# A change to a kernel

A Trainium2 kernel in raw Bass. Each change is traced through the code before it is run; then its result is given, and at the end why.

## The inputs

From the reference program:

~~~python
D_MODEL = 1024
BATCH = 1
SEQ = 128
DEPTH = 1
DEC_BATCH = 1
DEC_SEQ = 512
PAST_LEN = 128
F32 = jnp.float32
GRID_W = 64
EPS = 1e-6
FNET_W = 256
FNET_GROUPS = 4
LRU_W = 256
LRU_BLOCKS = 4
LRU_CONV = 4
LRU_C = 8.0
SC_W = 256
SC_CONV = 3
MLA_HEADS = 8
Q_LORA = 384
KV_LORA = 256
NOPE = 64
ROPE = 32
V_DIM = 64
QK_DIM = NOPE + ROPE
MLA_OUT = MLA_HEADS * V_DIM
N_FREQ = ROPE // 4
ROPE_BASE = 10000.0
ATTN_SCALE = QK_DIM ** -0.5
Q_BLOCK = 128
N_BRANCH = 4
IN_WIDTHS = (FNET_W, LRU_W, LRU_W, SC_W, SC_W, SC_W, Q_LORA, KV_LORA, ROPE)
D_IN = FNET_W + 2 * LRU_W + 3 * SC_W + Q_LORA + KV_LORA + ROPE
N_GROUPS = 4
EXP_PER_GROUP = 8
N_EXPERTS = N_GROUPS * EXP_PER_GROUP
TOP_K = 2
D_EXPERT = 256
kernel_name = 'hybrid_diffusion_prefix_trunk_step'
~~~

The reference program's inputs, by name, type and shape:

~~~text
x_prompt: float32 [1, 128, 1024]
x_sample: float32 [1, 512, 1024]
cache_ckv: float32 [1, 1, 128, 256]
cache_krope: float32 [1, 1, 128, 32]
state_rglru: float32 [1, 1, 2, 256]
c: float32 [1, 1024]
c_ctx: float32 [1024]
norm1_g: float32 [1, 1024]
norm2_g: float32 [1, 1024]
w_ada: float32 [1, 1024, 6144]
b_ada: float32 [1, 6144]
w_in: float32 [1, 1024, 2208]
lru_conv: float32 [1, 4, 256]
lru_wa: float32 [1, 2, 4, 64, 64]
lru_ba: float32 [1, 2, 256]
lru_wx: float32 [1, 2, 4, 64, 64]
lru_bx: float32 [1, 2, 256]
lru_lam: float32 [1, 2, 256]
sc_conv: float32 [1, 3, 256]
g_qa: float32 [1, 384]
w_qb: float32 [1, 384, 8, 96]
g_kva: float32 [1, 256]
w_kvb: float32 [1, 256, 8, 128]
g_qn: float32 [1, 96]
g_kn: float32 [1, 96]
w_pf: float32 [1, 256, 1024]
w_pl: float32 [1, 256, 1024]
w_ps: float32 [1, 256, 1024]
w_pm: float32 [1, 512, 1024]
w_gate: float32 [1, 1024, 4096]
w_out: float32 [1, 1024, 1024]
w_gr: float32 [1, 1024, 4]
b_gr: float32 [1, 4]
w_er: float32 [1, 1024, 32]
b_er: float32 [1, 32]
w1: float32 [1, 32, 1024, 256]
w3: float32 [1, 32, 1024, 256]
w2: float32 [1, 32, 256, 1024]
~~~

## The kernel

This version passes the check below. Parts that the changes do not touch are left out, as marked.

~~~python
from contextlib import ExitStack
import numpy as np
import concourse.bass as bass
from concourse import mybir
P = 128
D = 1024
KD = D // P
NLAT = 512
NCTX = 128
NT = NLAT + NCTX
TT = NT // P
LT = NLAT // P
# ... lines 13 to 15 left out
H = 8
NOPE, ROPE, VD = 64, 32, 64
QK = NOPE + ROPE
# ... lines 19 to 21 left out
QKV = QL + KVL + ROPE
# ... lines 23 to 25 left out
ADA = 6 * D // P
# ... lines 27 to 45 left out
RING = 4096
EW = KD * 2 * FE + 2 * D
# ... lines 48 to 53 left out
def columns(parts):
    at, where = 0, {}
    for name, width in parts:
        where[name] = (at, at + width)
        at += width
    return where, at
# ... lines 60 to 65 left out
TINY, NTINY = columns([("ss1", TT), ("ss2", TT), ("ssq", 2 * TT), ("sskr", KT), ("rs", 16), ("mhalf", 10),
# ... lines 67 to 77 left out
FRONT += [("vk0", 2), ("vk1", 2), ("kt0", 1), ("vk2", 2), ("kt1", 1), ("vk3", 2), ("kt2", 1), ("vk4", 2), ("kt3", 1),
          ("vk5", 2), ("kt4", 1), ("q0", 1), ("kt5", 1), ("q1", 1), ("qt0", 1), ("q2", 1), ("qt1", 1), ("q3", 1),
          ("qt2", 1), ("q4", 1), ("qt3", 1), ("qt4", 1)]
JOB = {n: i for i, (n, _) in enumerate(FRONT)}
def filled_count(name):
    return JOB[name] + 1
def drained_count(n):
    return sum(d for i, (_, d) in enumerate(FRONT[:n + 1]) if i % 4 == n % 4)
# ... lines 86 to 93 stand in the diff
UNITS = [(2 * p + j, t) for p in range(H // 2) for t in range(TT) for j in range(2)]
PER_PAIR = 2 * TT
# ... lines 96 to 101 stand in the diff
        def sb(name, n, dt=F32):
            return ctx.enter_context(nc.sbuf_tensor(name, [P, n], dt))
        def sem(name):
            return ctx.enter_context(nc.semaphore(name))
        def view(t, at, *shape):
            v = t[:, at:at + int(np.prod(shape))]
            if len(shape) == 1:
                return v
            names = "abcd"[:len(shape)]
            return v.rearrange(f"p ({' '.join(names)}) -> p {' '.join(names)}",
                               **{x: s for x, s in zip(names[1:], shape[1:])})
        psum = ctx.enter_context(nc.psum_tensor("psum", [P, 4, 1024], F32))
        r_w = sb("r_w", 2 * RING)
        xg = view(r_w, EW, 2, D)
        r_h = sb("r_h", KD * NT)
        h1T = view(r_h, 0, KD, NT)
        x1 = view(r_h, 0, TT, D)
        r_a = sb("r_a", H * KEYS)
        xtok = view(r_a, 0, TT, D)
        kT = view(r_a, 0, H, KEYS)
        r_bv = sb("r_bv", KD * NT + 5 * QKV)
        r_b, r_v = r_bv[:, 0:KD * NT], r_bv[:, KD * NT:KD * NT + 5 * QKV]
        adarow = view(r_b, 0, 4 * D)
        qT = view(r_b, 0, H, NT)
        merged = view(r_b, 0, KD, NT)
        h2T = view(r_b, 0, KD, NT)
        y_sb = view(r_bv, EW, 2, D)
# ... lines 129 to 136 left out
        probT = [view(r, 0, 2, LT, NT) for r in (r_w, r_c)]
        probT_ctx = [view(r, PT, 2, NCTX) for r in (r_w, r_c)]
        inv_all = view(r_c, PT + 2 * NCTX, NT)
        r_t = sb("r_t", 2 * H * QK)
        r_sq = sqbuf = sb("sqbuf", H * QK)
        uf = view(r_t, 0, 2, NT)
        tokbuf = view(r_t, 0, 2, H, QK)
        hT = view(r_t, 0, 2, 2, P)
        part_hot = view(r_t, 0, 2 * TT, P)
        gate_e = view(r_t, 2 * FE, 2, FE)
        prob = [r_t[:, 0:NT], r_t[:, NT:2 * NT], r_sq[:, 0:NT]]
        x_hT_sb = view(r_t, 4 * FE, 2, C)
        x_gate = view(r_t, 4 * FE + 2 * C, FE)
        sqx = view(r_v, 0, D)
        qkv_tok = view(r_v, 0, TT, QKV)
        v_sb = view(r_v, 0, KT, H * VD)
        h2_early = view(r_v, 0, H2_EARLY, D)
# ... lines 154 to 161 left out
        r_ys = sb("r_ys", 6 * NT + 4 * D)
        wring = [r_w[:, 0:RING], r_w[:, RING:2 * RING], r_a[:, 0:RING], r_ys[:, 0:RING]]
        r_y, r_s = r_ys[:, 0:6 * NT], r_ys[:, 6 * NT:6 * NT + 4 * D]
        yf = view(r_y, 0, 2, NT)
        yl = view(r_y, 2 * NT, 2, NT)
        ys = view(r_y, 4 * NT, 2, NT)
# ... lines 168 to 178 stand in the diff
        lruw = view(r_lru, 0, 8, P)
        h2 = [h2_early[:, t, :] for t in range(H2_EARLY)] + [view(r_ckv, 0, D), view(r_lru, 0, D)]
        wexp = [r_a[:, 0:EW], r_c[:, 0:EW], r_w[:, 0:EW], r_ys[:, 0:EW]]
        x_wexp = r_bv[:, 0:EW]
        x_rows = r_ys[:, EW:EW + D]
        yab = [view(r_w, t * 2 * D, 2, D) for t in range(4)] + [view(r_a, 0, 2, D)]
        col_hot = view(r_ys, EW, 2 * TT, TCOLS, 3)
        xgT = [view(r_ckv, 0, KD, P), view(r_lru, 0, KD, P)]
        x_xgT = view(r_ckv, D, KD, C)
# ... lines 188 to 204 left out
        R = {}
        at = 0
        for n, w in (("lg", TT * LOGITS), ("e4", TT * NG), ("q4", TT * NG), ("og", TT * NG), ("mul", TT * NE),
                     ("ein", TT * NE8), ("q8", TT * NE8), ("o1", TT * NE8), ("o2", TT * NE8), ("m1", TT * NE),
                     ("m2", TT * NE), ("msum", (2 * TT + 1) * NE), ("pre", TT * NE), ("t3", TT * NE), ("gmax", TT),
                     ("gw", TT), ("mm", TT), ("v1", TT), ("v2", TT), ("ed", TT), ("mul2", 2 * TT * NE), ("sl", 2 * TT), ("part", 2 * TT), ("n", NE), ("ovn", NE),
                     ("incl", NE), ("db", NE), ("one", NE), ("cmp", XCH * NE), ("xe", XCH), ("ge", 2 * TT * (TCOLS + 1)), ("hot", 2 * TT * TCOLS)):
            R[n] = (at, at + w)
            at += w
        assert at <= 5 * QKV
        def r(name):
            return r_v[:, R[name][0]:R[name][1]]
# ... lines 217 to 224 left out
        def tiny(name, i=0, n=None):
            lo, hi = TINY[name]
            return tinys[:, lo + i:(lo + i + n) if n else hi]
# ... lines 228 to 240 left out
        rows_d = nc.dram_tensor("rows_scratch", [8, D], F32, kind="Internal").ap()
        h2_d = nc.dram_tensor("h2_scratch", [NT, D], F32, kind="Internal").ap()
        table_d = nc.dram_tensor("table_scratch", [2 * (TCOLS - PAIRS), C, 3], I32, kind="Internal").ap()
        y_d = nc.dram_tensor("y_scratch", [2 * NT, D], F32, kind="Internal").ap()
# ... lines 245 to 251 stand in the diff
        s_asum = sem("modulation_summed")
        s_scond = sem("scond_ready")
        s_aact = sem("early_act")
# ... lines 255 to 269 left out
        s_yl = sem("yl_ready")
# ... lines 271 to 286 left out
        s_pT = sem("probT_ready")
        s_V = sem("pv_filled")
        s_ri = sem("sum_inverted")
# ... lines 290 to 298 stand in the diff
        s_wo = sem("wout_filled")
        s_x1 = sem("x1_ready")
        s_sq2 = sem("x1_squares")
# ... lines 302 to 350 left out
        def take(eng, name):
            eng.wait_ge(filled, filled_count(name))
# ... lines 353 to 363 left out
                return copy(probT[p % 2][:, h % 2, t, :], psum[:, 2, 0:NT])
            return copy(probT_ctx[p % 2][:, h % 2, :], psum[:, 2, 0:NCTX])
        def ring_wait(eng, name):
# ... lines 367 to 372 stand in the diff
                    with eng.If(o * XBLOCK < n_x):
                        with eng.Fori(0, XBLOCK) as i:
                            with eng.If(o * XBLOCK + i < n_x):
# ... lines 376 to 378 left out
        def _(sp):
            def load(name, dst, src):
                sp.dma_start(dst, src).then_inc(loaded[name], 16)
            def ring_free(name):
                slot, i = USE[name]
                if i:
                    before = RING_USES[slot][i - 1]
                    sp.wait_ge(filled, filled_count(LAST_JOB.get(before, before.replace("ada", "ar"))))
            def ring(name, src):
                ring_free(name)
                slot, _ = USE[name]
                sp.dma_start(wring[slot][:, 0:src.shape[1]], src).then_inc(ring_loaded[slot], 16)
            x_dram = a["x"].rearrange("(t p) d -> p t d", p=P)
            sp.sem_inc(x_go, 1)
# ... lines 393 to 403 left out
            sp.wait_ge(filled, filled_count(f"xt{KD - 1}"))
# ... lines 405 to 415 left out
            for i in range(8, ADA_CHUNKS):
                ring(f"ada{i}", a["w_ada"][i])
            ring("qkvA", a["w_qkv"][0])
# ... lines 419 to 429 stand in the diff
            sp.dma_start(out["krope"], kr_tok[:, LT, :]).then_inc(s_out, 16)
# ... lines 431 to 441 stand in the diff
            def load_w2(e):
                sp.dma_start(wexp[e % 4][:, W13:EW], a["w_e"][e, :, W13:EW]).then_inc(w2_loaded[e % 4], 16)
# ... lines 444 to 457 stand in the diff
                load(n, dst, rows_d[2 * i:2 * i + 2, :].partition_broadcast(P))
            for t in range(TT):
                sp.wait_ge(s_h2, t + 1)
# ... lines 461 to 471 left out
            def load_chunk(x):
                sp.wait_ge(x_go, x + 1)
                sp.wait_ge(s_over, 32)
                e = sp.value_load(xinfo[0:1, bass.ds(x, 1)], min_val=0, max_val=NE - 1)
                sp.dma_start(xtab[0:C, :], table_d[bass.ds(x, 1), :, :].rearrange("a p k -> (a p) k")) \
                    .then_inc(x_idx, 16)
                sp.dma_start(x_wexp, a["w_e"][bass.ds(e, 1), :, :].rearrange("a p n -> (a p) n")).then_inc(x_w, 16)
# ... lines 479 to 500 left out
        def _(pe):
            mm, flip = nc.tensor.matmul, nc.tensor.transpose
# ... lines 503 to 507 left out
            def both(o, w, x, **flags):
                mm(o[:, 0:NLAT], w, x[:, 0:NLAT], **flags)
                return mm(o[:, NLAT:NT], w, x[:, NLAT:NT], **flags)
            def modulation(ch):
                w = ring_wait(pe, f"ada{ch}").rearrange("p (k n) -> p k n", k=KD)
                o = begin(f"ar{ch}")
                for kk in range(2):
                    for j in range(4):
                        ins = mm(o[32 * j:32 * (j + 1), 0:512], scond32[:, 2 * j + kk, :], w[:, 2 * j + kk, :],
                                 start=(kk == 0), stop=(kk == 1))
                ins.then_inc(filled, 1)
            def modulation_T(name, chunks):
                o = begin(name)
                wait_drained(pe, *[f"ar{ch}" for ch in chunks])
                for i, ch in enumerate(chunks):
                    for m in range(4):
                        at = ch % 8 * 512 + m * P
                        ins = flip(o[:, (4 * i + m) * P:(4 * i + m + 1) * P], adarow[:, at:at + P], ident)
                ins.then_inc(filled, 1)
            def tokens_T(k):
# ... lines 528 to 530 left out
                ins.then_inc(filled, 1)
# ... lines 532 to 546 left out
            def wide_z(name):
# ... lines 548 to 552 left out
                ins.then_inc(filled, 1)
            def lru_gates(d, j):
                for x in range(2):
# ... lines 556 to 558 left out
                    both(o, lruw[:, (d * 2 + x) * 2 + j, :], xc[:, j, :], start=True, stop=True).then_inc(filled, 1)
# ... lines 560 to 584 left out
            for t in range(TT):
# ... lines 586 to 589 left out
                ins.then_inc(filled, 1)
# ... lines 591 to 594 left out
            for j in range(2):
# ... lines 596 to 603 left out
                ins.then_inc(filled, 1)
            def qkv(t):
# ... lines 606 to 611 left out
                ins.then_inc(filled, 1)
            def latents_T(t):
# ... lines 614 to 617 left out
                ins.then_inc(filled, 1)
# ... lines 619 to 628 left out
            flip(o[0:8 * KD, 0:P], rowsrc.rearrange("p i k -> p (i k)"), ident).then_inc(filled, 1)
            def keys_values(t):
# ... lines 631 to 634 left out
                w = ring_wait(pe, "wkv")[:, 0:2 * D].rearrange("p (k n) -> p k n", k=2)
                for k in range(2):
                    for n in range(2):
                        ins = mm(o[:, n * 512:(n + 1) * 512], ckvT[:, k, t * P:(t + 1) * P],
                                 w[:, k, n * 512:(n + 1) * 512], start=(k == 0), stop=(k == 1))
                ins.then_inc(filled, 1)
            def queries(t):
                o = begin(f"q{t}")
                w = ring_wait(pe, "wq")[:, 0:3 * H * QK].rearrange("p (k n) -> p k n", k=3)
                for k in range(3):
                    x = qcT[:, k, t * P:(t + 1) * P]
                    mm(o[:, 0:512], x, w[:, k, 0:512], start=(k == 0), stop=(k == 2))
                    ins = mm(o[:, 512:H * QK], x, w[:, k, 512:H * QK], start=(k == 0), stop=(k == 2))
                ins.then_inc(filled, 1)
            def heads_T(name, n):
# ... lines 650 to 653 left out
                ins.then_inc(filled, 1)
# ... lines 655 to 663 left out
            heads_T("qt4", KT + TT - 1)
            for s in range(4):
                pe.wait_ge(drained[s], LAST_IN_SLOT[s])
            def scores(i):
# ... lines 668 to 671 left out
                if t < LT:
                    mm(o[:, 0:NLAT], q, kT[0:QK, h, 0:NLAT], start=True, stop=True)
                    ins = mm(o[:, NLAT:NT], q, kT[0:QK, h, NT:KEYS], start=True, stop=True)
                else:
                    ins = mm(o[:, 0:NCTX], q, kT[0:QK, h, NLAT:NT], start=True, stop=True)
# ... lines 677 to 687 left out
            def values(p):
# ... lines 689 to 691 left out
                for j, kt in enumerate((0, 1, 2, 3, 5)):
                    for i in range(2):
                        at = (2 * p + i) * VD
                        mm(psum[i * VD:(i + 1) * VD, 3, 0:NLAT], v_sb[:, kt, at:at + VD],
                           probT[p % 2][:, i, :, j * P:(j + 1) * P], start=(j == 0), stop=(j == LT))
                for i in range(2):
                    at = (2 * p + i) * VD
                    ins = mm(psum[i * VD:(i + 1) * VD, 3, NLAT:NT], v_sb[:, LT, at:at + VD], probT_ctx[p % 2][:, i, :],
                             start=True, stop=True)
                ins.then_inc(s_V, 1)
            def inverse(p, taken):
                pe.wait_ge(s_ri, p + 1)
                pe.wait_ge(s_pT, taken)
                for t in range(TT):
                    for i in range(2):
                        w = rinv[:, p % 2, t, i:i + 1].broadcast_to([P, VD])
                        ins = mm(psum[i * VD:(i + 1) * VD, 2, t * P:(t + 1) * P], w, ident, start=True, stop=True)
# ... lines 709 to 717 left out
                    inverse(i // PER_PAIR - 1, i + 1)
            values(H // 2 - 1)
            inverse(H // 2 - 1, len(UNITS))
            pe.wait_ge(s_oTd, 4)
# ... lines 722 to 742 stand in the diff
                    for n in range(2):
                        ins = mm(psum[:, t % 2, n * 512:(n + 1) * 512], merged[:, k, t * P:(t + 1) * P],
                                 w[:, (k % 4) * D + n * 512:(k % 4) * D + (n + 1) * 512],
# ... lines 746 to 758 left out
            def logits(t):
                pe.wait_ge(s_htd, t + 1)
                for k in range(KD):
# ... lines 762 to 769 stand in the diff
                    ins = output_half(t, half)
                    if half:
                        ins.then_inc(s_wo, 1)
# ... lines 773 to 786 left out
            for back in range(TT, -1, -1):
                ins = mm(psum[:, 1, 0:(TT + 1) * NE], ones[:, :] if back else tri,
# ... lines 789 to 791 left out
            for j in range(2 * TT):
                ins = mm(psum[:, 1, 512:512 + 3 * TCOLS], part_hot[:, j, :], col_hot[:, j].rearrange("p c k -> p (c k)"),
# ... lines 794 to 799 left out
            def hidden(halves):
                for k in range(KD):
                    for lo, w, xT in halves:
                        ins = mm(psum[lo:lo + C, 1, 0:2 * FE], xT[:, k, :], w[:, k * 2 * FE:(k + 1) * 2 * FE],
# ... lines 804 to 809 left out
            def project(halves, y):
                for n in range(2):
                    for f in range(2):
                        for lo, w, hid in halves:
                            at = W13 + f * D + n * 512
                            ins = mm(y[lo:lo + C, n * 512:(n + 1) * 512], hid[:, f, :], w[:, at:at + 512],
# ... lines 816 to 821 left out
            for p in range(PAIRS):
# ... lines 823 to 839 left out
                if p:
                    continue
# ... lines 842 to 857 left out
        def _(act):
            step = stepper(act, act_step)
            A = nc.scalar.activation
            act.wait_ge(loaded["cond"], 16)
            A(scond, cond, ACT.Tanh, scale=0.5).then_inc(s_aact, 1)
            act.wait_ge(s_lam, 1)
            A(tiny("lr"), tiny("lm"), ACT.Exp, scale=-1.0).then_inc(s_aact, 1)
            act.wait_ge(loaded["x0"], 16)
            for t in range(TT):
# ... lines 867 to 870 left out
                A(sqx, xtok[:, t, :], ACT.Square, scale=D ** -0.5, accum_out=tiny("ss1", t, 1)).then_inc(s_sq1, 1)
# ... lines 872 to 874 left out
            def modulate(k):
                o = take(act, f"xt{k}")
                A(h1T[:, k, 0:NLAT], o[:, 0:NLAT], ACT.Identity, bias=ada[:, k, 0:1], scale=mod1[:, k, 0:1])
                A(h1T[:, k, NLAT:NT], o[:, NLAT:NT], ACT.Identity, bias=ada[:, k, 1:2],
                  scale=mod1[:, k, 1:2]).then_inc(drain(f"xt{k}"), 1)
# ... lines 880 to 889 left out
            def copy_z(n):
                o = take(act, n)
                kind, j = n[:-1], int(n[-1])
                if kind == "xl":
                    A(xl_pad[:, j, XLAT:XLAT + NLAT], o[:, 0:NLAT], ACT.Copy)
                    A(xl_pad[:, j, XCTX:XCTX + NCTX], o[:, NLAT:NT], ACT.Copy).then_inc(drain(n), 1)
# ... lines 896 to 900 left out
            def lru_act(n):
# ... lines 902 to 908 left out
                A(lt[:, 1, :], o[:, 0:NT], ACT.Tanh, bias=tiny("hb", 4 + n, 1), scale=0.5) \
                    .then_inc(drain(f"l{d}{j}i"), 1)
                wait_drained(act, f"l{d}{j}r")
                step(A(lt[:, 2, :], lt[:, 0, :], ACT.Exp, bias=tiny("nsp4", n, 1), scale=tiny("nsp4", n, 1)))
                A(lt[:, 0, :], lt[:, 0, :], ACT.Tanh, bias=tiny("sp4", n, 1), scale=tiny("sp4", n, 1))
                A(lt[:, 3, :], lt[:, 2, :], ACT.Square).then_inc(s_lact, 1)
            def lru_root(n):
                act.wait_ge(s_ldve, 3 * n + 1)
                A(lt[:, 3, :], lt[:, 3, :], ACT.Sqrt, scale=0.25).then_inc(s_lact, 1)
# ... lines 918 to 933 left out
            for j in range(2):
                act.wait_ge(s_gpoly, j + 1)
                A(yf[:, j, :], yf[:, j, :], ACT.Tanh, scale=GELU_C).then_inc(s_gtanh, 1)
# ... lines 937 to 948 left out
            for t in range(TT):
# ... lines 950 to 952 left out
                A(sqbuf[:, 0:QL], o[:, 0:QL], ACT.Square, scale=QL ** -0.5, accum_out=ssq[:, t, 0:1])
                A(sqbuf[:, QL:QL + KVL], o[:, QL:QL + KVL], ACT.Square, scale=KVL ** -0.5,
                  accum_out=ssq[:, t, 1:2]).then_inc(s_ssq, 1)
            def keys_act(t):
# ... lines 957 to 959 left out
                A(sqbuf[:, 0:H * NOPE], o[:, 0:H * NOPE], ACT.Square).then_inc(s_kss, 1)
                A(v_sb[:, t, :], o[:, 512:1024], ACT.Copy).then_inc(drain(f"vk{t}"), 1)
            def keys_T(t):
                o = take(act, f"kt{t}")
                A(kT[0:QK, :, t * P:(t + 1) * P], o[0:QK, :].rearrange("p (h n) -> p h n", h=H), ACT.Copy) \
                    .then_inc(drain(f"kt{t}"), 1)
            def queries_act(t):
                o = take(act, f"q{t}")
                act.wait_ge(s_krs, KT + t)
                A(sqbuf[:, :], o[:, 0:H * QK], ACT.Square).then_inc(s_kss, 1)
# ... lines 970 to 978 left out
            def exps(i):
# ... lines 980 to 986 left out
                A(prob[i % 3][:, 0:w], psum[:, i % 2, 0:w], ACT.Exp, bias=tiny("nmx", i % 2, 1),
                  accum_out=rsum[:, p % 2, t, h % 2:h % 2 + 1]).then_inc(s_prob, 1)
            def take_inverse(p):
# ... lines 990 to 992 left out
                A(inv_all, psum[:, 2, 0:NT], ACT.Copy).then_inc(s_bcd, 1)
            for i in range(2):
                exps(i)
            for i in range(len(UNITS)):
                if i % 2:
                    act.wait_ge(s_T, i + 1)
                    take_T(act, i, lambda o, x: A(o, x, ACT.Copy)).then_inc(s_pT, 1)
                if i + 2 < len(UNITS):
                    exps(i + 2)
# ... lines 1002 to 1013 stand in the diff
                    act.wait_ge(s_sq2, t)
                A(view(r_t, 0, D), x1[:, t, :], ACT.Square, scale=D ** -0.5,
                  accum_out=tiny("ss2", t, 1)).then_inc(s_sq2, 1)
            def take_h2T(t):
                act.wait_ge(s_ht, t + 1)
                A(h2T[:, :, t * P:(t + 1) * P], psum[:, 3, :].rearrange("p (k n) -> p k n", k=KD), ACT.Copy) \
# ... lines 1020 to 1028 left out
            A(r("e4"), r("e4"), ACT.Exp).then_inc(s_ract, 1)
            act.wait_ge(s_rexp, 2)
            A(r("ed"), r("ed"), ACT.Exp).then_inc(s_ract, 1)
            act.wait_ge(s_tab, 2)
            def take_pair_T(p):
                act.wait_ge(s_xT, p + 1)
                A(xgT[p % 2], psum[:, 0, :].rearrange("p (k n) -> p k n", k=KD), ACT.Copy).then_inc(s_xTd, 1)
            take_pair_T(0)
            for p in range(PAIRS):
                act.wait_ge(s_A, p + 1)
                A(gate_e[:, p % 2, :], psum[:, 1, 0:FE], ACT.Tanh, scale=0.5).then_inc(s_eth, 1)
# ... lines 1040 to 1044 left out
                A(y_sb[:, p % 2, 0:512], psum[:, 2 + p % 2, 0:512], ACT.Copy, scale=pair_w[:, p]).then_inc(s_ya, 1)
                if p:
                    continue
                act.wait_ge(s_slot, 1)
                n_x = act.value_load(xinfo[0:1, XCH:XCH + 1], min_val=0, max_val=XCH)
                def chunk(x):
                    act.wait_ge(x_T, x + 1)
                    A(x_xgT, psum[:, 0, :].rearrange("p (k n) -> p k n", k=KD)[:, :, 0:C], ACT.Copy) \
                        .then_inc(x_Td, 1)
                    act.wait_ge(x_A, x + 1)
                    A(x_gate[0:C, :], psum[0:C, 1, 0:FE], ACT.Tanh, scale=0.5).then_inc(x_th, 1)
                    act.wait_ge(x_Y, x + 1)
                    A(x_rows[0:C, :], psum[0:C, 3, :], ACT.Copy, scale=x_wt[0:C]).then_inc(x_yd, 1)
                overflow(act, n_x, chunk)
        @block.vector
        def _(dve):
# ... lines 1061 to 1105 left out
            def take_modulation(name, dst, bias):
# ... lines 1107 to 1109 left out
                v.tensor_tensor(dst, adasum.rearrange("p (g m) c -> p g m c", g=2), bias, ALU.add).then_inc(s_asum, 1)
# ... lines 1111 to 1127 left out
            def take_late(i):
                at = 16 + 8 * i
                take_modulation(f"ada_b{i}", ada[:, at:at + 8, :].rearrange("p (g m) c -> p g m c", g=2),
                                spread(col("b_ada", at, 8).rearrange("p (g m) -> p g m", g=2), 3, 2))
            def conv(src, width, taps, w, dst, lat, cx, done):
# ... lines 1133 to 1140 left out
                at = cx - lat
                v.scalar_tensor_tensor(out=dst[:, NLAT:NT], in0=src[:, at + k:at + k + NCTX], scalar=w(k),
                                       in1=convt[:, at:at + NCTX], op0=ALU.mult, op1=ALU.add).then_inc(done, 1)
# ... lines 1144 to 1161 left out
            def lru_dve(n):
# ... lines 1163 to 1171 left out
                if d == 0:
# ... lines 1173 to 1178 left out
                    dve.sem_inc(s_ldve, 1)
                else:
# ... lines 1181 to 1189 left out
                    dve.sem_inc(s_ldve, 1)
                    v.scalar_tensor_tensor(out=yl[:, j, :], in0=yl[:, j, :], scalar=0.5, in1=gl[:, j, :],
                                           op0=ALU.mult, op1=ALU.mult).then_inc(s_yl, 1)
# ... lines 1193 to 1251 left out
            dve.sem_inc(s_rowsT, 1)
            def keys_dve(t):
                o, b = take(dve, f"vk{t}"), t % 2
                if t >= 2:
                    dve.wait_ge(filled, filled_count(f"kt{t - 2}"))
# ... lines 1257 to 1259 left out
                step(v.tensor_reduce(rs[:, b, :], sqbuf[:, 0:512].rearrange("p (h n) -> p h n", h=H), AX.X, ALU.add))
# ... lines 1261 to 1269 left out
            def queries_dve(t):
                n = KT + t
                o, b = take(dve, f"q{t}"), n % 2
                dve.wait_ge(filled, filled_count(f"kt{n - 2}" if n - 2 < KT else f"qt{n - 2 - KT}"))
# ... lines 1274 to 1276 left out
                step(v.tensor_reduce(rs[:, b, :], sqbuf[:, :].rearrange("p (h n) -> p h n", h=H), AX.X, ALU.add))
# ... lines 1278 to 1309 left out
            for i in range(len(UNITS)):
# ... lines 1311 to 1316 left out
                if p and i % PER_PAIR == 0:
                    invert(p - 1)
                if p and i % PER_PAIR == 1:
# ... lines 1320 to 1344 stand in the diff
                k = 0 if t < LT else 1
                dve.wait_ge(s_wo, t + 1)
                if t:
# ... lines 1348 to 1356 left out
            wide2 = view(r_y, 2 * D, D)
# ... lines 1358 to 1371 left out
            def first_of_max(x, n, m, eq, hot, rev):
                step(v.tensor_tensor(eq, x, spread(m, 2, n), ALU.is_equal))
                step(v.tensor_tensor(eq, eq, spread(const(rev), 1, TT), ALU.mult))
                step(v.tensor_reduce(r("mm"), eq, AX.X, ALU.max))
                step(v.tensor_tensor(hot, eq, spread(r("mm"), 2, n), ALU.is_equal))
            step(v.tensor_reduce(r("gmax"), lg[:, :, 0:NG], AX.X, ALU.max))
            v.tensor_tensor(r3("e4", NG), lg[:, :, 0:NG], spread(r("gmax"), 2, NG), ALU.subtract).then_inc(s_rexp, 1)
            first_of_max(lg[:, :, 0:NG], NG, r("gmax"), r3("q4", NG), r3("og", NG), "rev4")
# ... lines 1380 to 1382 left out
            for g in range(NG):
                v.tensor_tensor(r3("mul", NE)[:, :, g * NE8:(g + 1) * NE8], lg[:, :, NG + g * NE8:NG + (g + 1) * NE8],
                                spread(r3("og", NG)[:, :, g], 2, NE8), ALU.mult).then_inc(s_part, 1)
# ... lines 1386 to 1397 left out
            v.tensor_tensor(r("ed"), r("v2"), r("v1"), ALU.subtract).then_inc(s_rexp, 1)
            for g in range(NG):
                gg = spread(r3("og", NG)[:, :, g], 2, NE8)
# ... lines 1401 to 1419 left out
            step(v.tensor_tensor(r("db"), r("incl"), r("ovn"), ALU.subtract))
            step(v.tensor_scalar(r("db"), r("db"), float(C), float(MAIN - C), ALU.mult, ALU.add))
            step(v.tensor_tensor(r("db"), r("db"), const("ebase"), ALU.subtract))
# ... lines 1423 to 1426 left out
            both = r_v[:, R["m1"][0]:R["m2"][1]].rearrange("p (i n) -> p i n", i=2)
            step(v.tensor_tensor(r("mul2").rearrange("p (i n) -> p i n", i=2), spread(r("t3"), 1, 2), both, ALU.mult))
# ... lines 1429 to 1432 left out
            step(v.tensor_reduce(r("part"), ge, AX.X, ALU.add))
            step(v.scalar_tensor_tensor(out=r("part"), in0=r("part"), scalar=-float(P), in1=r("sl"), op0=ALU.mult,
                                        op1=ALU.add))
            step(v.tensor_scalar(r("part"), r("part"), float(P), None, ALU.add))
# ... lines 1437 to 1449 left out
            for p in range(PAIRS):
# ... lines 1451 to 1464 left out
                if p:
                    continue
# ... lines 1467 to 1480 left out
            for t in range(TT):
# ... lines 1482 to 1485 left out
                if t in BY_POOL:
                    ins.then_inc(s_ysum, 1)
                    continue
# ... lines 1489 to 1491 left out
        def _(pool):
            g = nc.gpsimd
            step = stepper(pool, pool_step)
            def rstd(x, n, done, add_eps=True):
                if add_eps:
                    step(g.tensor_scalar(x, x, EPS, None, ALU.add))
                g.tensor_tensor(x, x, tiny("mhalf", 0, n), ALU.pow).then_inc(done, 1)
# ... lines 1499 to 1510 left out
            def rotate(src, dst, cos, sin, shape, m):
# ... lines 1512 to 1517 left out
                g.tensor_tensor(dst[0], tmp[0], tmp[1], ALU.subtract)
                return g.tensor_tensor(dst[1], tmp[2], tmp[3], ALU.add)
# ... lines 1520 to 1534 left out
            for t in range(TT):
# ... lines 1536 to 1540 left out
                ins = g.tensor_tensor(tail, tail, spread(row("gq"), 1, H), ALU.mult)
                if t < LT:
                    step(ins)
                    halves = (tail[:, :, 0:HALF], tail[:, :, HALF:ROPE])
# ... lines 1545 to 1550 stand in the diff
            def gather(dst, idx, done):
                pool.indirect_dma_start(dst, None, h2_d, bass.IndirectOffsetOnAxis(ap=idx, axis=0),
                                        bounds_check=NT - 1, oob_is_err=False).then_inc(done, 16)
            def scatter(src, idx, done):
                pool.indirect_dma_start(y_d, bass.IndirectOffsetOnAxis(ap=idx, axis=0), src, None,
                                        bounds_check=2 * NT - 1, oob_is_err=False).then_inc(done, 16)
# ... lines 1557 to 1565 left out
            for p in range(PAIRS):
# ... lines 1567 to 1571 left out
                if p != 1:
                    continue
                pool.wait_ge(s_slot, 1)
                n_x = pool.value_load(xinfo[0:1, XCH:XCH + 1], min_val=0, max_val=XCH)
                pool.sem_inc(x_pause, 1)
# ... lines 1577 to 1591 left out
            for i, t in enumerate(BY_POOL):
# ... lines 1593 to 1622 left out
def kernel(x_prompt, x_sample, cache_ckv, cache_krope, state_rglru, c, c_ctx,
           norm1_g, norm2_g, w_ada, b_ada, w_in, lru_conv, lru_wa, lru_ba, lru_wx, lru_bx,
           lru_lam, sc_conv, g_qa, w_qb, g_kva, w_kvb, g_qn, g_kn, w_pf, w_pl, w_ps, w_pm,
           w_gate, w_out, w_gr, b_gr, w_er, b_er, w1, w3, w2):
# ... lines 1627 to 1637 left out
    for x, w in enumerate((f(lru_wa)[0], f(lru_wx)[0])):
# ... lines 1639 to 1650 left out
    gate = f(w_gate)[0].reshape(KD, P, 4, KD, P)
# ... lines 1652 to 1670 left out
        "w_br": _tiles(wbr, P),
# ... lines 1672 to 1676 left out
    ins, given = {}, {}
# ... lines 1678 to 1680 left out
        ins[name] = nc.dram_tensor(f"in_{name}", list(v.shape), F32, kind="ExternalInput").ap()
# ... lines 1682 to 1688 left out
~~~

## The check

Each version is built for the chip and then run in the instruction-level simulator with its race detector on. The run must end, and the outputs must be finite and agree with the reference within bounds. A version can fail by a data race, a semaphore race, a deadlock, NaN or inf, wrong values, a read of memory that it has not written, or a refusal by the build. The simulator fills memory that was never written with NaN and refuses most reads of bytes that still belong to an earlier tile. The race detector takes semaphore waits and drains, with what follows from them, as order. Queue order serves between TensorE's matmuls and transposes, except in the row-tile case below; on another engine it does not order a compute instruction's write after an earlier compute instruction's read, whatever the distance. It also counts as data races, when nothing orders them, two engines on one PSUM bank and 32-partition quadrant, reads included; two matmuls from different row tiles of one tiling mode into one bank and quadrant; and two Pool instructions in which different Q7 cores both read or both write the same 16 partitions, the cores being counted from each operand's start partition. A wait on an engine's compute instruction covers its earlier compute instructions. Most reads of SBUF or PSUM bytes last written under another tensor's name are refused, padding included.

## Change 1, to the kernel above

~~~diff
--- before.py
+++ after.py
@@ -86,8 +86,8 @@
 LAST_IN_SLOT = [drained_count(max(i for i in range(len(FRONT)) if i % 4 == s)) for s in range(4)]
 RING_USES = [["ada0", "ada3", "win1", "dft", "wq"], ["ada2", "win0", "win2", "qkvA", "wkv"],
              [f"ada{i}" for i in range(4, ADA_CHUNKS)] + ["qkvB"], ["ada1"]]
-for half, gates in enumerate(RING_USES[:2]):
-    gates += [f"gate{i}" for i in range(half, KD, 2)] + ["woutA" if half == 0 else "woutB"]
+RING_USES[0].append("woutA")
+RING_USES[1].append("woutB")
 USE = {n: (slot, i) for slot, names in enumerate(RING_USES) for i, n in enumerate(names)}
 LAST_JOB = {"win0": "c1", "win1": "gl1", "win2": "uf1", "dft": "fy1", "qkvA": "qkv4", "qkvB": "qkv4", "wkv": "vk5",
             "wq": "q4"}
@@ -96,6 +96,8 @@
 H2_EARLY = 3
 BY_POOL = (0, 1, 2)
 BRANCH = [(0, 2), (2, 4), (4, 6), (6, 10)]
+HK, HT = KD // 2, NT // 2
+GATE_UNITS = KD // 2 * 4
 def build(nc, a, out):
     ctx = ExitStack()
     with ctx:
@@ -168,11 +170,14 @@
         lt = view(r_s, 0, 4, NT)
         xc = view(r_s, 4 * NT, 2, NT)
         convt = sqbuf[:, 0:XW]
-        wb = view(r_s, 0, 2, 10, P)
-        gth = view(r_s, 20 * P, 2, NT)
+        h1_mix = view(r_s, 0, 3, HK, HT)
+        w_mix = [view(r_w, at, HK, P) for at in (3 * D, 3 * D + 512, RING + 3 * D, RING + 3 * D + 512)]
         rot = view(r_s, 20 * P, 4, P)
-        acc = view(r_v, 0, NT)
-        gtmp = sqbuf[:, 0:NT]
+        acc = view(r_v, 0, 2, NT)
+        gth = view(r_v, 2 * NT, 2, NT)
+        p1_sb, u2_sb = r_v[:, 4 * NT:4 * NT + HT], r_v[:, 4 * NT + HT:5 * NT]
+        u3_sb, u4_sb = sqbuf[:, 0:HT], sqbuf[:, HT:NT]
+        gtmp = view(r_t, 0, 4, HT)
         g1_row, a2_row, b2_row, g2_row = (view(r_y, 0, 2, D), view(r_s, 0, 2, D), view(r_s, 2 * D, 2, D),
                                           view(r_d, 0, 2, D))
         r_lru = sb("lruw", 8 * P)
@@ -245,7 +250,7 @@
         loaded = {n: sem("loaded_" + n) for n in ("cond", "cols", "x0", "x1", "consts", "rows", "lruw", "ckv", "krc", "wr",
                                                   "xres", "g1r", "a2r", "b2r", "g2r")}
         ring_loaded = [sem(f"ring_loaded{i}") for i in range(4)]
-        wb_loaded = [sem(f"wb_loaded{i}") for i in range(2)]
+        unit_loaded = [sem(f"gate_unit_loaded{i}") for i in range(2)]
         filled = sem("front_filled")
         drained = [sem(f"drained{i}") for i in range(4)]
         s_set = sem("memsets_done")
@@ -290,9 +295,13 @@
         s_bc = sem("inverse_spread")
         s_bcd = sem("inverse_taken")
         s_oTd = sem("oT_ready")
-        s_G = sem("gate_filled")
+        s_h1m = sem("h1_mixed")
+        s_wm = sem("weights_mixed")
+        s_P = sem("gate_product")
+        s_keep = sem("product_kept")
+        s_gadd = sem("gate_summed")
+        s_gth = sem("gate_ready")
         s_R = sem("branch_filled")
-        s_gth = sem("gate_ready")
         s_mrg = sem("branch_taken")
         s_add = sem("branch_added")
         s_mdone = sem("merged_ready")
@@ -367,6 +376,9 @@
             slot, i = USE[name]
             eng.wait_ge(ring_loaded[slot], 16 * (i + 1))
             return wring[slot]
+        def gate_bank(u, n):
+            at = (7 * u + n) % 4
+            return psum[:, at // 2, at % 2 * 512:at % 2 * 512 + HT]
         def overflow(eng, n_x, body):
             with eng.If(n_x > 0):
                 with eng.Fori(0, (XCH + XBLOCK - 1) // XBLOCK) as o:
@@ -419,11 +431,15 @@
             ring("qkvB", a["w_qkv"][1])
             ring("wkv", a["w_kv"])
             ring("wq", a["w_q"])
-            def gate_weights(m, s):
-                sp.dma_start(wring[s], a["w_gate"][bass.ds(m + s, 1), :, :]
-                             .rearrange("a p n -> (a p) n")).then_inc(ring_loaded[s], 16)
-                sp.dma_start(wb[:, s], a["w_br"][bass.ds(m + s, 1), :, :]
-                             .rearrange("a p (k n) -> (a p) k n", k=10)).then_inc(wb_loaded[s], 16)
+            def gate_unit(u):
+                i, b = divmod(u, 4)
+                lo, hi = BRANCH[b]
+                slot = r_w[:, u % 2 * RING:u % 2 * RING + 3 * D]
+                for j in range(2):
+                    sp.dma_start(slot[:, j * D:(j + 1) * D], a["w_gate"][2 * i + j, :, b * D:(b + 1) * D]) \
+                        .then_inc(unit_loaded[u % 2], 16)
+                    sp.dma_start(slot[:, 2 * D + j * (hi - lo) * P:2 * D + (j + 1) * (hi - lo) * P],
+                                 a["w_br"][2 * i + j, :, lo * P:hi * P]).then_inc(unit_loaded[u % 2], 16)
             sp.wait_ge(s_fin, 4)
             sp.dma_start(out["rglru"], tiny("fin")).then_inc(s_out, 16)
             wait_drained(sp, "ct4")
@@ -431,11 +447,9 @@
             sp.dma_start(out["ckv"].rearrange("p (k t) -> p k t", k=2), ckvT[:, :, NLAT:NT]).then_inc(s_out, 16)
             sp.wait_ge(s_rowsT, 1)
             sp.dma_start(rows_d.rearrange("i (k p) -> (i k) p", p=P), rowsT[0:8 * KD, :]).then_inc(s_rowsd, 16)
-            sp.wait_ge(s_yl, 2)
             sp.wait_ge(s_V, 3)
-            for s in range(2):
-                ring_free(f"gate{s}")
-                gate_weights(0, s)
+            for u in range(2):
+                gate_unit(u)
             sp.wait_ge(s_oTd, 4)
             def load_w13(e):
                 sp.dma_start(wexp[e % 4][:, 0:W13], a["w_e"][e, :, 0:W13]).then_inc(w13_loaded[e % 4], 16)
@@ -444,14 +458,13 @@
             for e in range(2):
                 load_w13(e)
                 load_w2(e)
-            with sp.Fori(2, KD - 1, 2) as m:
-                for s in range(2):
-                    sp.wait_ge(s_R, (m + (s - 1)) * 4)
-                    gate_weights(m, s)
-            for i in range(2):
-                sp.wait_ge(s_R, 4 * (KD - 1 + i))
+            for u in range(2, GATE_UNITS):
+                sp.wait_ge(s_P, 7 * (u - 1))
+                gate_unit(u)
+            for i, done in enumerate((7 * (GATE_UNITS - 1) + 5, 7 * GATE_UNITS)):
+                sp.wait_ge(s_P, done)
                 sp.dma_start(wring[i], a["w_out"][i]).then_inc(ring_loaded[i], 16)
-            sp.wait_ge(s_mdone, KD)
+            sp.wait_ge(s_mdone, GATE_UNITS)
             sp.wait_ge(s_rowsd, 16)
             load("xres", x1, x_dram)
             for i, (n, dst) in enumerate((("g1r", g1_row), ("a2r", a2_row), ("b2r", b2_row), ("g2r", g2_row))):
@@ -722,21 +735,50 @@
             pe.wait_ge(s_yl, 2)
             pe.wait_ge(s_ys, 2)
             inputs = [yf[:, 0], yf[:, 1], yl[:, 0], yl[:, 1], ys[:, 0], ys[:, 1]] + [oT[:, i] for i in range(4)]
-            with pe.Fori(0, KD - 1, 2) as m:
-                for s in range(2):
-                    pe.wait_ge(ring_loaded[s], m * 8 + 16 * (USE[f"gate{s}"][1] + 1))
-                    pe.wait_ge(wb_loaded[s], m * 8 + 16)
-                    w = wring[s].rearrange("p (b k n) -> p b k n", b=4, k=KD)
-                    for b, (lo, hi) in enumerate(BRANCH):
-                        og, ob = psum[:, (2 * b) % 4, :], psum[:, (2 * b + 1) % 4, :]
-                        pe.wait_ge(s_gth, m * 4 + (4 * s + b + 1))
-                        for k in range(KD):
-                            ins = both(og, w[:, b, k, :], h1T[:, k, :], start=(k == 0), stop=(k == KD - 1))
-                        ins.then_inc(s_G, 1)
-                        pe.wait_ge(s_mrg, m * 4 + (4 * s + b + 1))
+            lo_t, hi_t = slice(0, HT), slice(HT, NT)
+            def gate_product(u, n, w, x):
+                for k in range(HK):
+                    ins = mm(gate_bank(u, n), w[:, k, :], x[:, k, :], start=(k == 0), stop=(k == HK - 1))
+                ins.then_inc(s_P, 1)
+            pe.wait_ge(s_h1m, 4)
+            low, high = h1T[:, 0:HK, :], h1T[:, HK:KD, :]
+            for u in range(GATE_UNITS):
+                lo, hi = BRANCH[u % 4]
+                at = u % 2 * RING
+                pe.wait_ge(unit_loaded[u % 2], 64 * (u // 2 + 1))
+                w = view(r_w, at, 2, 2, HK, P)
+                wb = view(r_w, at + 2 * D, 2, hi - lo, P)
+                def branch(j):
+                    if u:
+                        pe.wait_ge(s_mrg, 4 * u)
+                    for n, part in enumerate((lo_t, hi_t)):
                         for kk in range(lo, hi):
-                            ins = both(ob, wb[:, s, kk, :], inputs[kk], start=(kk == lo), stop=(kk == hi - 1))
-                        ins.then_inc(s_R, 1)
+                            ins = mm(psum[:, 2 + j, n * 512:n * 512 + HT], wb[:, j, kk - lo, :], inputs[kk][:, part],
+                                     start=(kk == lo), stop=(kk == hi - 1))
+                    ins.then_inc(s_R, 1)
+                if u:
+                    pe.wait_ge(s_gadd, 7 * (u - 1) + 3)
+                gate_product(u, 0, w[:, 0, 0], low[:, :, lo_t])
+                if u:
+                    pe.wait_ge(s_gadd, 7 * (u - 1) + 5)
+                gate_product(u, 1, w[:, 0, 1], high[:, :, lo_t])
+                if u:
+                    pe.wait_ge(s_gadd, 7 * (u - 1) + 6)
+                pe.wait_ge(s_wm, 4 * u + 2)
+                gate_product(u, 2, w_mix[1], h1_mix[:, 1])
+                if u:
+                    pe.wait_ge(s_gadd, 7 * u)
+                pe.wait_ge(s_wm, 4 * u + 3)
+                gate_product(u, 3, w_mix[2], low[:, :, hi_t])
+                branch(0)
+                pe.wait_ge(s_keep, u + 1)
+                gate_product(u, 4, w_mix[0], h1_mix[:, 0])
+                pe.wait_ge(s_gadd, 7 * u + 1)
+                gate_product(u, 5, w[:, 1, 1], h1_mix[:, 2])
+                branch(1)
+                pe.wait_ge(s_gadd, 7 * u + 2)
+                pe.wait_ge(s_wm, 4 * u + 4)
+                gate_product(u, 6, w_mix[3], high[:, :, hi_t])
             def output_half(t, half):
                 w = ring_wait(pe, "woutA" if half == 0 else "woutB")
                 for k in range(4 * half, 4 * half + 4):
@@ -762,8 +804,7 @@
                     ins = mm(psum[:, 2, t * LOGITS:(t + 1) * LOGITS], h2T[:, k, t * P:(t + 1) * P], w_r[:, k, :],
                              start=(k == 0), stop=(k == KD - 1))
                 return ins
-            pe.wait_ge(s_mdone, KD)
-            pe.wait_ge(s_gth, 4 * KD + 2)
+            pe.wait_ge(s_mdone, GATE_UNITS)
             pe.wait_ge(loaded["wr"], 16)
             for half in range(2):
                 for t in range(2):
@@ -1002,12 +1043,20 @@
                 if i > PER_PAIR and i % PER_PAIR == 1:
                     take_inverse(i // PER_PAIR - 1)
             take_inverse(H // 2 - 1)
-            act.sem_inc(s_gth, 2)
-            with act.Fori(0, KD - 1, 2) as m:
-                for g in range(8):
-                    act.wait_ge(s_G, m * 4 + (g + 1))
-                    act.wait_ge(s_mrg, m * 4 + (g + 1))
-                    A(gth[:, g % 2, :], psum[:, (2 * g) % 4, 0:NT], ACT.Tanh, scale=0.5).then_inc(s_gth, 1)
+            def gate(j, half):
+                part = gth[:, j, half * HT:(half + 1) * HT]
+                A(part, part, ACT.Tanh, scale=0.5).then_inc(s_gth, 1)
+            for u in range(GATE_UNITS):
+                act.wait_ge(s_P, 7 * u + 1)
+                A(p1_sb, gate_bank(u, 0), ACT.Copy).then_inc(s_keep, 1)
+                act.wait_ge(s_gadd, 7 * u + 1)
+                gate(0, 0)
+                act.wait_ge(s_gadd, 7 * u + 5)
+                gate(1, 1)
+                act.wait_ge(s_gadd, 7 * u + 6)
+                gate(1, 0)
+                act.wait_ge(s_gadd, 7 * u + 7)
+                gate(0, 1)
             def squares(t):
                 act.wait_ge(s_x1, t + 1)
                 if t:
@@ -1320,25 +1369,51 @@
                     take_output(p - 1)
             invert(H // 2 - 1)
             take_output(H // 2 - 1)
-            dve.sem_inc(s_mrg, 2)
-            with dve.Fori(0, KD - 1, 2) as m:
-                for g in range(8):
-                    s, b = divmod(g, 4)
-                    dve.wait_ge(s_gth, m * 4 + (g + 3))
-                    dve.wait_ge(s_R, m * 4 + (g + 1))
-                    v.scalar_tensor_tensor(out=acc if b == 0 else gtmp, in0=gth[:, g % 2, :], scalar=1.0,
-                                           in1=psum[:, (2 * g + 1) % 4, 0:NT], op0=ALU.add, op1=ALU.mult) \
-                        .then_inc(s_mrg, 1)
-                    if b == 0:
-                        continue
-                    dve.wait_ge(s_mrg, m * 4 + (g + 3))
+            QUADS = ((0, 0), (1, 1), (1, 0), (0, 1))
+            for u in range(GATE_UNITS):
+                i, b = divmod(u, 4)
+                def merge(n):
+                    j, half = QUADS[n]
+                    part = slice(half * HT, (half + 1) * HT)
+                    dve.wait_ge(s_R, 2 * u + 1 + j)
+                    dve.wait_ge(s_gth, 4 * u + 1 + n)
+                    v.scalar_tensor_tensor(out=acc[:, j, part] if b == 0 else gtmp[:, n, :], in0=gth[:, j, part],
+                                           scalar=1.0, in1=psum[:, 2 + j, half * 512:half * 512 + HT], op0=ALU.add,
+                                           op1=ALU.mult).then_inc(s_mrg, 1)
+                def gather_branch(n):
+                    j, half = QUADS[n]
+                    part = slice(half * HT, (half + 1) * HT)
+                    dve.wait_ge(s_mrg, 4 * u + n + 1)
+                    if b > 1:
+                        dve.wait_ge(s_add, 8 * i + 4 * (b - 2) + n + 1)
                     if b < 3:
-                        v.tensor_tensor(acc, acc, gtmp, ALU.add).then_inc(s_add, 1)
-                        dve.wait_ge(s_add, m * 2 + (2 * s + b))
+                        v.tensor_tensor(acc[:, j, part], acc[:, j, part], gtmp[:, n, :], ALU.add).then_inc(s_add, 1)
                     else:
-                        v.tensor_tensor(merged[:, bass.ds(m + s, 1), :].rearrange("p a n -> p (a n)"), acc, gtmp,
-                                        ALU.add).then_inc(s_mdone, 1)
-                        dve.wait_ge(s_mdone, m + (s + 1))
+                        v.tensor_tensor(merged[:, 2 * i + j, part], acc[:, j, part], gtmp[:, n, :], ALU.add) \
+                            .then_inc(s_mdone, 1)
+                def gate_sum(product, more, dst):
+                    dve.wait_ge(s_P, 7 * u + product + 1)
+                    v.tensor_tensor(dst, gate_bank(u, product), more, ALU.add).then_inc(s_gadd, 1)
+                dve.wait_ge(s_keep, u + 1)
+                gate_sum(1, p1_sb, gth[:, 0, 0:HT])
+                gate_sum(2, p1_sb, u2_sb)
+                dve.wait_ge(s_gadd, 7 * u + 2)
+                gate_sum(3, u2_sb, u3_sb)
+                merge(0)
+                gate_sum(4, u2_sb, u4_sb)
+                dve.wait_ge(s_gadd, 7 * u + 3)
+                gate_sum(4, u3_sb, gth[:, 1, HT:NT])
+                gate_sum(5, u3_sb, gth[:, 1, 0:HT])
+                merge(1)
+                merge(2)
+                dve.wait_ge(s_gadd, 7 * u + 4)
+                gate_sum(6, u4_sb, gth[:, 0, HT:NT])
+                merge(3)
+                if b:
+                    for n in range(4):
+                        gather_branch(n)
+                if b == 3:
+                    dve.wait_ge(s_mdone, 4 * (i + 1))
             dve.wait_ge(loaded["xres"], 16)
             dve.wait_ge(loaded["g1r"], 16)
             def residual(t):
@@ -1545,6 +1620,29 @@
                     ins = rotate(halves, halves, spread(cos[:, t, :], 1, H), spread(sin[:, t, :], 1, H), None,
                                  lambda x: x.rearrange("p (h n) -> p h n", h=H))
                 ins.then_inc(s_tok, 1)
+            pool.wait_ge(filled, filled_count("qt4"))
+            low, high = h1T[:, 0:HK, :], h1T[:, HK:KD, :]
+            lo_t, hi_t = slice(0, HT), slice(HT, NT)
+            g.tensor_tensor(h1_mix[:, 0], low[:, :, hi_t], low[:, :, lo_t], ALU.subtract).then_inc(s_h1m, 1)
+            pool.wait_ge(s_h1m, 1)
+            g.tensor_tensor(h1_mix[:, 1], high[:, :, hi_t], h1_mix[:, 0], ALU.subtract).then_inc(s_h1m, 1)
+            pool.wait_ge(s_h1m, 2)
+            g.tensor_tensor(h1_mix[:, 2], high[:, :, lo_t], h1_mix[:, 1], ALU.subtract).then_inc(s_h1m, 1)
+            g.tensor_tensor(low[:, :, hi_t], high[:, :, hi_t], low[:, :, hi_t], ALU.subtract).then_inc(s_h1m, 1)
+            for u in range(GATE_UNITS):
+                pool.wait_ge(unit_loaded[u % 2], 64 * (u // 2 + 1))
+                w = view(r_w, u % 2 * RING, 2, 2, HK, P)
+                for n, (free, x, y, op) in enumerate(((5, w[:, 1, 0], w[:, 1, 1], ALU.add),
+                                                      (3, w_mix[0], w[:, 0, 0], ALU.subtract),
+                                                      (4, w[:, 0, 0], w[:, 1, 0], ALU.subtract),
+                                                      (7, w[:, 0, 1], w_mix[1], ALU.subtract))):
+                    if u:
+                        pool.wait_ge(s_P, 7 * (u - 1) + free)
+                    if n == 1:
+                        pool.wait_ge(s_wm, 4 * u + 1)
+                    if n == 3:
+                        pool.wait_ge(s_wm, 4 * u + 2)
+                    g.tensor_tensor(w_mix[n], x, y, op).then_inc(s_wm, 1)
             for t in range(TT):
                 pool.wait_ge(s_sq2, t + 1)
                 rstd(tiny("ss2", t, 1), 1, s_r2)
~~~

### Trace

1. The hunks in order.
 - RING_USES: drops the gate entries; woutA and woutB become index 5 of slots 0 and 1.
 - Constants: HK=4, HT=320, GATE_UNITS=16.
 - Views: h1_mix in r_s; four w_mix tiles in r_w; acc, gth, p1_sb, u2_sb in r_v; u3_sb, u4_sb in sqbuf; gtmp in r_t.
 - Semaphores: unit_loaded, s_h1m, s_wm, s_P, s_keep and s_gadd come, s_gth only moves; s_G and wb_loaded go.
 - gate_bank: banks 0..3 of psum rows 0 and 1.
 - SP: gate_unit makes four DMAs per unit; the wout loads follow s_P.
 - PE: seven products per unit, branches in banks 4..7.
 - ACT: keeps product 0 and runs four tanh parts.
 - DVE: seven sums, four merges, four gathers.
 - Pool: four h1 operations and four weight mixtures per unit.

2. Extents, in floats. h1_mix takes 3·4·320 = 3840 of r_s's 4096. In r_v, acc is 0..1280, gth 1280..2560, p1_sb 2560..2880 and u2_sb 2880..3200, within 5·672 = 3360. gtmp takes 1280 of 1536, and u3/u4 take 640 of 768. A unit slot holds 2·1024 gate weights plus at most 2·4·128 branch weights, 3072 in all. w_mix[0] is r_w 3072..3584, w_mix[1] 3584..4096, w_mix[2] 7168..7680 and w_mix[3] 7680..8192. All fit, and every operand is SBUF for Pool.

3. Does the algebra hold? The mixtures are S1=w10+w11, S2=S1-w00, S3=w00-w10, S4=w01-S2. The h1 side is T1=lowhi-lowlo, T2=highhi-T1, h1_mix[2]=highlo-T2, and low's high half becomes highhi-lowhi. Sums: P0+P1 is (0,0). U2=P0+S2·T2, U3=U2+S3·T3, U4=U2+S1·T1. U3+S1·T1 is (1,1), U3+w11·h1_mix[2] is (1,0), and U4+S4·highhi is (0,1). Correct.

4. Does the Pool front part race? h1_mix[:,2] overlies rot (2560..3072), which Pool rotations used. `pool.wait_ge(filled, filled_count("qt4"))` follows the last query transpose, which consumes the tokens that Pool finishes after its rotations; PE's wait for them is in left-out lines. The in-place write of low's high half follows `pool.wait_ge(s_h1m, 2)`, which covers Pool's earlier read of it. PE starts after s_h1m 4. No fault shows in the printed lines.

5. Is a gate bank overwritten before it is read? Product q reuses the bank of q-4. For u≥1:
 - n=0 replaces product 3 of u-1, read by sum 3: wait 7(u-1)+3.
 - n=1 replaces product 4, read by sums 4 and 5: wait +5.
 - n=2 replaces product 5: wait +6.
 - n=3 replaces product 6: wait 7u.
 - n=4 replaces product 0: s_keep u+1.
 - n=5 and n=6 wait for sums 1 and 2.
 
 For u=15, n=3 waits s_gadd 105. Branch banks wait s_mrg 4u, all merges of u-1. The bank sharing closes.

6. Could the engines wait in a cycle? In u=0, PE issues products 0..3 and branch(0). ACT keeps P0, and DVE makes sums 1..3. ACT's gate(0,0) needs sum 1, and merge(0) needs R 1 and gth 1. Products 4 and 5 need keep 1 and gadd 1, then branch(1) follows. DVE reaches sums 5 and 6, and ACT's gates 2 and 3 follow them. Product 6 needs gadd 2 and s_wm 4, and sum 7 then releases gate 4. Pool in u=1 needs s_P 5, 3, 4 and 7, all reachable. No cycle.

7. DVE write after read: sum 1 of u+1 rewrites gth[0,0:320], which merge(0) of u read. It waits s_P 7(u+1)+2; product 1 had waited s_gadd 7u+5, and merge(0) precedes that sum in DVE's queue, so the wait covers it. u2, u4, gtmp and the other gth parts fall behind DVE waits on later s_gadd values (+2, +3, +4). s_add counts 8 per i: b=2 waits 8i+n+1 and b=3 waits 8i+4+n+1. s_mdone reaches 16. p1_sb is rewritten only after product 0 of u+1, which waited for gadd 7u+3, past sums 1 and 2. Closed.

8. Loads into r_w. Units 0 and 1 follow s_V 3, so values(0) and values(2), the users of probT[0], are finished. Unit u≥2 waits s_P 7(u-1), so all seven products of u-2 are done. Product 6 had waited `s_wm, 4 * u + 4`, so Pool's reads of that slot are also done. Four DMAs give 64 per unit, matching 64·(u//2+1). woutA is the sixth use of slot 0, and ring_wait's 96 matches.

9. w_mix reuse by Pool. w_mix[0] is rewritten after s_P 7(u-1)+5, its last PE reader. w_mix[1] is rewritten after s_P +3 and after `s_wm, 4 * u + 1`; that wait covers the n=3 operation of u-1, which read w_mix[1]. w_mix[2] waits +4, w_mix[3] waits +7. Closed inside the loop.

10. What protects w_mix[1] at the exit? SP runs `enumerate((7 * (GATE_UNITS - 1) + 5, 7 * GATE_UNITS))`, so it waits s_P 110 and then `sp.dma_start(wring[0], a["w_out"][0])`. wring[0] is all of r_w 0..4096, which contains w_mix[0] and w_mix[1]. At s_P 110, products 0..4 of unit 15 are complete, so PE has finished w_mix[1] (product 2) and w_mix[0] (product 4).

11. Pool also reads w_mix[1]. Its n=3 entry is `(7, w[:, 0, 1], w_mix[1], ALU.subtract)`. For u=15 it waits s_P 105 and s_wm 62, reads r_w 3584..4096 and raises s_wm to 64. Does s_P 110 imply s_wm 64? Before product 2, PE waits s_wm 62; before product 3, s_wm 63. branch(0) waits s_mrg 60 and product 4 waits s_keep 16. The only wait for s_wm 64 is before product 6, which raises s_P to 112. The s_gadd 105 and s_mrg 60 increments belong to unit 14 work, and s_keep 16 follows only product 0 of unit 15. Nothing leading to s_P 110 includes Pool's last mixture.

12. Does SP get that order elsewhere? Its previous s_P wait was 98, for unit 15's load, and its other earlier waits precede it. Nothing makes the DMA wait for the Pool read. Sync and GpSimd are independent instruction streams joined only by semaphores, as the Trainium skill's architecture page states. The woutA write and Pool's read of 3584..4096 are therefore unordered. woutB waits s_P 112, which includes s_wm 64, so only slot 0 is exposed.

13. Remaining tail: xres, a2r and b2r load after s_mdone 16, which follows every product and branch. output_half also waits 16, and the final rows of psum are free by then. No further fault.

14. The fault is the woutA DMA over w_mix[1] while Pool's last mixture may still read it. In usual timing Pool runs ahead and the values would be right, but an order-based race detector sees no edge on any schedule. The forecast is a data race.

Verdict before the run: it fails with a data race (chance of passing: 6 in 100).

### Result

The version failed with a data race.

~~~text
RaceCondition: Single-core race (core 0)
WRITE(r_w) without proper synchronization with prior op READ(r_w) which is Pool instruction #135, but this WRITE is only synchronized with Pool instructions through #134. The current op is SDMA packets on HWDGE queue of SP (qSPDynamicHW) engines 0,1,2,3,4,5,6,7,8,9,10,11,12,13,14,15 (#102 on engine 0).
Prior Instruction I-6235 :  PL TensorTensor wait:S[weights_mixed]>=62 out=[dt.float32@r_w_set+7680:[[8192, 128], [1, 512]]] in=[dt.float32@r_w_set+4608:[[8192, 128], [1, 512]], dt.float32@r_w_set+3584:[[8192, 128], [1, 512]]] op=AluOpType.subtract  update:S[weights_mixed]++1
Current Instruction I-192 :  SP DMACopy wait:S[gate_product]>=110 out=[dt.float32@r_w_set:[[8192, 128], [1, 4096]]] in=[dt.float32@in_w_out_set:[[4096, 128], [1, 4096]]] queue=qSPDynamicHW mode=Copy oob_is_err=True cce_op=AluOpType.bypass single_packet=False ant_dge_precooked=True  update:S[ring_loaded0]+=16
~~~

## Trying a fix

Steps 10 to 12 found this: Pool I-6235 (reading `r_w` 3584..4096, after `weights_mixed` 62) is unordered with SP's I-192, whose only shown wait is `gate_product` 110. SP must wait for `s_wm` 64 itself; `woutB` already gets that order through product 6 and count 112.

~~~diff
--- before.py
+++ after.py
@@ -462,4 +462,5 @@
                 sp.wait_ge(s_P, 7 * (u - 1))
                 gate_unit(u)
+            sp.wait_ge(s_wm, 4 * GATE_UNITS)
             for i, done in enumerate((7 * (GATE_UNITS - 1) + 5, 7 * GATE_UNITS)):
                 sp.wait_ge(s_P, done)
~~~

The count 4 * 16 = 64 is reached only when Pool's last mixture is complete, so its read precedes the `woutA` write. No cycle arises: that mixture needs unit 15's load, already issued, and `s_P` 105, neither of which depends on the output weights. No space or other count changes. The remaining risk is a second race in the tail, possibly against left-out lines, though the printed waits there appear to close. Chance of passing: 90 in 100.

The patched version passed the check.

The run confirms that waiting for `s_wm` 64 orders the load after Pool's last mixture, and the check finds no other fault; the patched version was not run on a chip. The patch cures the fault with one line. It gives up only the freedom to issue the `woutA` load before that mixture completes. Moving the `woutA` wait to `s_P` 112 would also give the order, but with more of it than needed.

## Why change 1 failed

The deciding rule, that a wait orders only what the counted increments follow from, is the check's. Before the change Pool read nothing in the gate slots, and SP's waits on `s_R` covered PE, their only reader.

A chip is exposed too. The Trainium skill's architecture page calls unsynchronised access by independent engines a real hazard: a late Pool would mix w_out values into S4 and give wrong numbers. How often was not run.

The trace in hindsight. The forecast was right, by the real cause. Step 11 decided it, with steps 10 and 12, on exactly the pair and range in the message.

Step 4 rested partly on left-out PE lines. Step 14's "In usual timing Pool runs ahead" is a guess, not run. The patched version, which adds only the `s_wm` wait, shows that the trace missed no other fault that the check finds.

To carry over. When a buffer gains a second reader on another engine, check that the waits before the next write to it, by a DMA or an engine, together imply that engine's last read, especially in the final trip, where an awaited count may stop before the instruction that waited for that read.
